# A change to a kernel

A Trainium2 kernel in Tile. Each change is traced through the code before it is run; then its result is given, and at the end why.

## The inputs

From the reference program:

~~~python
D_MODEL = 1024
BATCH = 1
SEQ = 2048
DEPTH = 2
GRID_W = 64
CTX_LEN = 256
HEAD_DIM = 64
BLOCK_Q = 128
ROPE_THETA = 10000.0
EPS = 1e-6
NEG_INF = -1e30
A_HEADS = 8
A_KV_HEADS = 2
B_HEADS = 8
NA_ROWS = 8
NA_COLS = 16
C_HEADS = 4
D_HEADS = 8
D_KV_HEADS = 2
D_WINDOW = 128
MIX_EVEN = (A_HEADS + B_HEADS) * HEAD_DIM
MIX_ODD = C_HEADS * 2 * HEAD_DIM + D_HEADS * HEAD_DIM
EVEN_SPLITS = (A_HEADS * HEAD_DIM, A_KV_HEADS * HEAD_DIM, A_KV_HEADS * HEAD_DIM,
               B_HEADS * HEAD_DIM, B_HEADS * HEAD_DIM, B_HEADS * HEAD_DIM, MIX_EVEN)
ODD_SPLITS = (C_HEADS * 2 * HEAD_DIM, C_HEADS * 2 * HEAD_DIM, C_HEADS * 2 * HEAD_DIM,
              D_HEADS * HEAD_DIM, D_KV_HEADS * HEAD_DIM, D_KV_HEADS * HEAD_DIM, MIX_ODD)
IN_EVEN = sum(EVEN_SPLITS)
IN_ODD = sum(ODD_SPLITS)
N_EVEN = (DEPTH + 1) // 2
N_ODD = DEPTH // 2
SCALE = HEAD_DIM ** -0.5
kernel_name = 'hybrid_prefix_dit_block'
_drawn_inputs = setup_inputs
def setup_inputs(seed: int = 0) -> dict:
    key = jax.random.key(seed)
    ks = jax.random.split(key, 17)
    f32 = jnp.float32
    def nrm(k, shape, s):
        return jax.random.normal(k, shape, f32) * s
    return {
        'x': nrm(ks[0], (BATCH, SEQ, D_MODEL), 1.0),
        'c': nrm(ks[1], (BATCH, D_MODEL), 1.0),
        'ctx': nrm(ks[2], (BATCH, CTX_LEN, D_MODEL), 1.0),
        'c_ctx': nrm(ks[3], (D_MODEL,), 1.0),
        'w_mod': nrm(ks[4], (DEPTH, D_MODEL, 3 * D_MODEL), 0.5 * D_MODEL ** -0.5),
        'b_mod': nrm(ks[5], (DEPTH, 3 * D_MODEL), 0.02),
        'w_in_even': nrm(ks[6], (N_EVEN, D_MODEL, IN_EVEN), D_MODEL ** -0.5),
        'w_out_even': nrm(ks[7], (N_EVEN, MIX_EVEN, D_MODEL), MIX_EVEN ** -0.5),
        'a_q_norm': 1.0 + nrm(ks[8], (N_EVEN, HEAD_DIM), 0.02),
        'a_k_norm': 1.0 + nrm(ks[9], (N_EVEN, HEAD_DIM), 0.02),
        'b_rpb': nrm(ks[10], (N_EVEN, B_HEADS, 2 * NA_ROWS - 1, 2 * NA_COLS - 1), 0.1),
        'w_in_odd': nrm(ks[11], (N_ODD, D_MODEL, IN_ODD), D_MODEL ** -0.5),
        'w_out_odd': nrm(ks[12], (N_ODD, MIX_ODD, D_MODEL), MIX_ODD ** -0.5),
        'c_lambda': nrm(ks[13], (N_ODD, 4, HEAD_DIM), 0.1),
        'c_subln': 1.0 + nrm(ks[14], (N_ODD, 2 * HEAD_DIM), 0.02),
        'd_sinks': nrm(ks[15], (N_ODD, D_HEADS), 0.5),
        'final_norm': 1.0 + nrm(ks[16], (D_MODEL,), 0.02),
    }
def setup_inputs(seed=0):
    import zlib
    import numpy as np
    out = dict(_drawn_inputs(seed))
    spreads = {}
    factors = {'ctx': 3.459,
     'b_mod': 4.96,
     'a_q_norm': 8.0,
     'a_k_norm': 8.0,
     'b_rpb': 42.059,
     'c_lambda': 8.0,
     'c_subln': 37.469,
     'd_sinks': 64.0,
     'final_norm': 8.107}
    for name, (base, spread) in spreads.items():
        noise = np.random.default_rng([zlib.crc32(name.encode()), seed]).standard_normal(out[name].shape)
        drawn = base * np.exp(spread * noise) if base else spread * noise
        out[name] = jnp.asarray(drawn.astype(out[name].dtype))
    for name, factor in factors.items():
        out[name] = (out[name] * factor).astype(out[name].dtype)
    return out
~~~

## The kernel

This version passes the check below. Parts that the changes do not touch are left out, as marked.

~~~python
import math
from contextlib import ExitStack
import concourse.bass as bass
import concourse.tile as tile
from concourse import mybir
from concourse.masks import make_identity
F32 = mybir.dt.float32
F16 = mybir.dt.float16
AF = mybir.ActivationFunctionType
ALU = mybir.AluOpType
AX = mybir.AxisListType
PSUM = bass.MemoryType.PSUM
DRAM = bass.MemoryType.DRAM
P = 128
DM = 1024
NLAT = 2048
NCTX = 256
NTOK = NLAT + NCTX
NT = NTOK // P
NPAIR = NT // 2
HD = 64
NIN = 3328
EPS = 1e-6
# ... lines 24 to 26 left out
LAM0 = 0.8 - 0.6 * math.exp(-0.3)
PIECES = [(0, 1024), (1024, 1024), (2048, 256)]
class Build:
# ... lines 30 to 39 left out
    paced = ((0, 8), (1, 4))
    mbufs = 4
    lead = 1
    hbufs = 4
    earlyA = 1000
    mp0 = 9
    mrate = 3
# ... lines 47 to 55 stand in the diff
    pin = False
    boost = 60
    pbufs = 3
    lvec = ()
    def __init__(self, ctx, nc, tc, I, out):
        self.ctx, self.nc, self.tc, self.I, self.out = ctx, nc, tc, I, out
        self.flip = 0
        self.consts()
    def pool(self, stack, name, bufs=1, space=None, side="left"):
        kw = {} if space is None else {"space": space}
        if space is None:
            kw["side"] = side
        if space != DRAM:
            kw["reuse_waits"] = "tile"
        return stack.enter_context(self.tc.tile_pool(name=name, bufs=bufs, **kw))
    def mm(self, out, l, r, s=True, e=True, skip=False):
        return self.nc.tensor.matmul(out=out, lhsT=l, rhs=r, start=s, stop=e, skip_group_check=skip)
    def consts(self):
        nc, I = self.nc, self.I
        cp = self.cp = self.pool(self.ctx, "const")
        dp = self.dp = self.pool(self.ctx, "scratch", space=DRAM)
        self.idf = cp.tile([P, P], F32, name="idf")
# ... lines 78 to 80 left out
        self.ones = cp.tile([P, P], F32, name="ones")
        nc.vector.memset(self.ones, 1.0)
        self.sel = cp.tile([P, 4], F32, name="sel")
# ... lines 84 to 86 left out
        self.mhalf = cp.tile([P, 32], F32, name="mhalf")
        nc.vector.memset(self.mhalf, -0.5)
        self.lnp = cp.tile([P, 1], F32, name="lnp")
        nc.vector.memset(self.lnp, LNP)
        self.mod = [cp.tile([P, 24, 2], F32, name=f"mod{l}") for l in range(2)]
        self.sc = [cp.tile([P, 2, 8], F32, name=f"sc{l}") for l in range(2)]
# ... lines 93 to 100 stand in the diff
        self.G = [dp.tile([NTOK, DM], F32, name=f"G{l}") for l in range(2)]
        self.y = [dp.tile([NTOK, DM], F32, name=f"y{l}") for l in range(2)]
        self.x1 = [dp.tile([256, DM], F32, name=f"x1_{p}") for p in range(NPAIR)]
    def small(self, name, w=1):
        return self.smp.tile([P, w], F32, name=name, tag=f"s{w}_{name}")
    def powm(self, out, in_, w):
        self.nc.gpsimd.tensor_tensor(out=out, in0=in_, in1=self.mhalf[:, :w], op=ALU.pow)
    def cvecs(self, sp):
        nc, I = self.nc, self.I
        cc = sp.tile([16, P], F32, name="cc")
        nc.sync.dma_start(out=cc[0:8], in_=I["c"].rearrange("o (k p) -> (o k) p", p=P))
        nc.sync.dma_start(out=cc[8:16], in_=I["c_ctx"].rearrange("(k p) -> k p", p=P))
# ... lines 113 to 116 left out
        ps = self.ptr.tile([P, 512], F32, name="ptr")
# ... lines 118 to 126 left out
    def mod_cols(self, l, j, wp, on_pe):
        nc = self.nc
        wt = wp.tile([P, 8, 256], F32, name="wmod")
# ... lines 130 to 148 left out
        ps = pool[0].tile([P, 512], F32, name=pool[1])
# ... lines 150 to 157 left out
        bias = self.bT[:, 24 * l + 2 * j:24 * l + 2 * j + 2].unsqueeze(2).broadcast_to([P, 2, 2])
# ... lines 159 to 172 left out
        rs = self.small("hrs")
# ... lines 174 to 178 left out
    def norm_from_sum(self, part, norm, rnorm, pool="ptr"):
        nc = self.nc
        ps = getattr(self, pool).tile([P, 512], F32, name=pool)
# ... lines 182 to 186 left out
    def rows(self, src, p, t):
        return src[(2 * p + t) * P:(2 * p + t + 1) * P, :]
    def src_rows(self, l, p, t):
        if l:
            return self.x1[p][t * P:(t + 1) * P, :]
        if p < NPAIR - 1:
            return self.I["x"][0, (2 * p + t) * P:(2 * p + t + 1) * P, :]
        return self.I["ctx"][0, t * P:(t + 1) * P, :]
# ... lines 195 to 203 left out
        ss = self.small("ss", 2) if n == 1 else self.small("ss4", 4)
# ... lines 205 to 218 left out
        rs = self.small("xrs", 2)
# ... lines 220 to 229 left out
                ps2 = self.pS.tile([P, 1024], F32, name="pS")
            ps = ps2[:, kk * 512:kk * 512 + 512] if kk < 2 else self.pT.tile([P, 512], F32, name="pT")
# ... lines 232 to 254 left out
        st = self.wst.tile([P, 8, ncol], F32, name="wst")
        self.wload = nc.sync.dma_start(out=st, in_=src.rearrange("(k p) j -> p k j", p=P))
        tiles = [wp.tile([P, 2, ncol], F16, name=f"{tag}", tag=tag) for _ in range(8)]
# ... lines 258 to 263 left out
        rs = self.small("wrs")
# ... lines 265 to 271 left out
        self.F[key] = norm
        return tiles
    def project(self, hT, W, pin):
        ps = self.pmm.tile([P, 512], F32, name="pmm")
# ... lines 276 to 302 left out
        C = self.rope_c[:, 2 * p:2 * p + 2].unsqueeze(2).broadcast_to([P, 2, nh, HD])
# ... lines 304 to 317 left out
        src = ps[:, :].rearrange("p (t x) -> p t x", t=2)[:, :, :nh * HD].rearrange("p t (h d) -> p t h d", d=HD)
        if rope and p < NPAIR - 1:
            src = self.rope(src, p, nh, nc.vector, nc.vector)[:, :, :nh]
        HL = self.tp.tile([P, 2, 4, 2, HD], F16, name="HL")
# ... lines 322 to 326 left out
        for sv, hv, lv in views:
# ... lines 328 to 331 left out
        src = ps[:, :].rearrange("p (t x) -> p t x", t=2)[:, :, :nh * HD].rearrange("p t (h d) -> p t h d", d=HD)
# ... lines 333 to 339 left out
        rs = self.small("rsq", 8)
# ... lines 341 to 349 left out
        HL = self.tp.tile([P, 2, 4, 2, HD], F16, name="HL")
        nc.scalar.copy(out=HL[:, :, :nh, 0], in_=xr)
# ... lines 352 to 371 left out
        src = ps[:, :].rearrange("p (t x) -> p t x", t=2)[:, :, c0:c0 + nh * d].rearrange("p t (h d) -> p h t d", d=d)
# ... lines 373 to 389 left out
    def col(self, name, w=1):
        return self.cp.tile([P, w], F32, name=name)
    def hf(self, l, key, c, name, extra=None):
        nc = self.nc
        t = self.col(name)
        nc.vector.tensor_scalar(out=t, in0=self.F[key], scalar1=self.hn[l], scalar2=c, op0=ALU.mult, op1=ALU.mult)
        if extra is not None:
            nc.vector.tensor_tensor(out=t, in0=t, in1=extra, op=ALU.mult)
        return t
    def pv(self, O, H, L, v, first, last, skip=False):
# ... lines 400 to 402 left out
    def t_block(self, Q, qs, segs, parts, tiles, nadd, add, esc, out, sink=None):
        nc = self.nc
        n = len(tiles)
        S = self.pS.tile([P, 1024], F32, name="pS")
# ... lines 407 to 409 left out
        for j, (c, w, bias) in enumerate(parts):
# ... lines 411 to 438 left out
        a, c0 = nadd * P, 0
        for part in (tiles[:min(nadd, 4)], tiles[min(nadd, 4):]):
            if not part:
                continue
            T = self.pT.tile([P, 512], F32, name="pT")
# ... lines 444 to 456 left out
        H = self.ap.tile([P, 896], F16, name="Ph", bufs=3)
        L = self.ap.tile([P, 896], F16, name="Pl", bufs=3)
        nc.scalar.copy(out=H[:, :n * P], in_=Sb[:, :n * P])
        nc.gpsimd.tensor_tensor(out=L[:, :n * P], in0=Sb[:, :n * P], in1=H[:, :n * P], op=ALU.subtract)
        yield
        O = self.pO.tile([P, 512], F32, name="pO")
# ... lines 463 to 552 left out
    def b_head(self, h, esc, esc8):
        nc = self.nc
        K = self.load_kq(0, 18 + h, "K")
        Q = self.load_kq(0, 10 + h, "Q")
        V = self.load_v(self.v64[0], 2 + h)
        UE, UI, VE, VI = self.b_bias(h, esc8)
        yb = self.yp.tile([P, NT, HD], F32, name="yb")
        cs, ct = self.segs(K, NLAT, 0, 256), self.tiles(K, V, (16, 17))
# ... lines 561 to 606 left out
        K, V = KV
        h = 4 * g + hq
        Q = self.load_kq(1, 16 + h, "Q")
# ... lines 610 to 627 left out
        def turn():
            if len(q) >= 1 and q[-1]:
                next(q[-1][0])
            if len(q) >= 2 and q[-2]:
                next(q[-2][0])
            yield True
            if len(q) >= self.depth:
                b = q.pop(0)
                if b:
                    for _ in b[0]:
                        pass
                    for f in b[1]:
                        f()
                yield True
        for blk, after in blocks:
# ... lines 643 to 665 left out
            mx = self.smf.tile([P, 5], F32, name="mx")
            for j in range(5):
                c, n = j * 512, min(512, NTOK - j * 512)
                ps = self.pM.tile([P, 512], F32, name="pM")
# ... lines 670 to 679 left out
        pz = self.pM.tile([P, 512], F32, name="pM")
# ... lines 681 to 689 left out
        S = self.pSs[1].tile([P, 1024], F32, name="pS")
        for j, kt in enumerate(kts):
# ... lines 692 to 696 left out
        H = self.wp.tile([P, 1024], F16, name="H", bufs=self.lag + 2)
        L = self.wp.tile([P, 1024], F16, name="L", bufs=self.lag + 2)
        nc.scalar.copy(out=H[:, :n], in_=Pm[:, :n])
        eng = nc.vector if g in self.lvec else nc.gpsimd
        eng.tensor_tensor(out=L[:, :n], in0=Pm[:, :n], in1=H[:, :n], op=ALU.subtract)
        return kts, H, L
    def r_values(self, kts, H, L, Ov, V, d):
        for j, kt in enumerate(kts):
# ... lines 705 to 727 left out
        def values():
            u, g, args, V = pend.pop(0)
            if g == 0:
                o = self.pO.tile([P, 512], F32, name="pO")
                self.Ov = o.rearrange("p (t x) -> p t x", t=2)
            self.r_values(*args, self.Ov, V, d)
            if g == 4:
                with self.tc.high_priority(offset=self.boost):
                    finish(u, self.Ov)
# ... lines 737 to 766 left out
            return self.pM.tile([P, 512], F32, name="pM")
        return self.pX.tile([P, 512], F32, name="pX")
    def out_pair(self, l, p, y2, W, gate, ks=range(8), src=None, xos=None, dst=None, base=0, maxima=None):
        nc = self.nc
        ks = list(ks)
        c0, c1 = (ks[0] - base) * P, (ks[-1] + 1 - base) * P
# ... lines 773 to 824 left out
        self.xos = out
# ... lines 826 to 828 left out
        ss = self.small("fss")
        nc.scalar.activation(out=junk, in_=xo, func=AF.Square, accum_out=ss)
        nc.vector.tensor_scalar(out=ss, in0=ss, scalar1=1.0 / DM, scalar2=EPS, op0=ALU.mult, op1=ALU.add)
        rs = self.small("frs")
# ... lines 833 to 835 left out
    def bcast(self, src, n, name, pool):
        t = pool.tile([P, n], F32, name=name)
        self.nc.sync.dma_start(out=t, in_=bass.AP(tensor=src.tensor, offset=src.offset, ap=[[0, P], [1, n]]))
        return t
    def layer_front(self, l, stack):
        nc, I = self.nc, self.I
# ... lines 842 to 855 left out
        xns, W = {}, None
# ... lines 857 to 878 left out
        for ci, (name, c0) in enumerate(chunks):
# ... lines 880 to 944 left out
            if ci == (2 if l == 0 else 0):
                mods.drain()
# ... lines 947 to 969 left out
        self.wst = self.pool(s, f"wst{l}", 1)
# ... lines 971 to 979 left out
        side = ("left", "right")[l]
# ... lines 981 to 988 left out
    def esc(self, name, l, kq, kk):
        nc = self.nc
        e = self.hf(l, kq, 0.125 * 2.0 ** -30, f"esc_{name}", self.F[kk])
        nc.vector.tensor_tensor(out=e, in0=e, in1=self.hn[l], op=ALU.mult)
        n = self.col(f"nesc_{name}")
        nc.vector.tensor_scalar(out=n, in0=e, scalar1=T15, scalar2=None, op0=ALU.mult)
        r = self.col(f"resc_{name}")
        nc.vector.reciprocal(out=r, in_=n)
        nc.vector.tensor_scalar(out=r, in0=r, scalar1=-1.0, scalar2=None, op0=ALU.mult)
        return e, None, r, n
# ... lines 999 to 1011 left out
        for _ in attn:
            pass
    def dense_kv(self, l, unit, vsrc, h, pool, w, tag):
        nc = self.nc
        KH = pool.tile([P, NTOK], F16, name=f"KH{tag}")
        KL = pool.tile([65, NTOK], F16, name=f"KL{tag}")
        nc.sync.dma_start(out=KH[0:64], in_=self.qk[l][unit, 0:64])
        nc.sync.dma_start(out=KH[64:128], in_=self.qk[l][unit, 0:64])
        nc.sync.dma_start(out=KL[0:64], in_=self.qk[l][unit, 64:128])
        nc.gpsimd.memset(KL[64:65], T15)
        if vsrc is None:
            return KH, KL
        V = pool.tile([P, NT, w], F16, name=f"V{tag}")
        nc.sync.dma_start(out=V, in_=vsrc[h])
        return KH, KL, V
    def layer0(self):
        nc, I = self.nc, self.I
        with ExitStack() as s:
# ... lines 1030 to 1072 left out
            def attn():
                self.attn_pools(0, s)
                self.bp = self.pool(s, "bias")
                self.cxp = self.pool(s, "cx", 2)
                self.mask_e = self.bp.tile([P, 2, 64], F32, name="mask_e")
                nc.sync.dma_start(out=self.mask_e, in_=I["mask_e"])
                self.b_tables()
                yield True
                yield from self.pipeline(blocks())
            self.interleave(self.layer_front(0, s), attn(), done, "vb0", self.rate0)
# ... lines 1083 to 1093 stand in the diff
            def prep():
                with ExitStack() as s2:
                    self.wst = self.pool(s2, "wstA", 2)
                    yield from self.out_weights(0, wo)
                for a in range(2):
                    gates[a] = yield from self.gate_row(0, a, wo, f"gate0{a}")
            filler.add(prep())
            def x0(p):
                return lambda t: self.src_rows(0, p, t)
            def x1(p):
                return lambda t: self.src_rows(1, p, t)
            def context():
                yc = [self.yp.tile([P, DM], F32, name=f"ya{t}") for t in range(2)]
# ... lines 1107 to 1112 left out
            def front(u):
                return self.r_front(0, u[1], u[0], kvs(u[1] // 4)[0])
            def back(u):
                qb, h = u
                if h == 0:
                    ya = [self.yp.tile([P, DM], F32, name=f"ya{t}") for t in range(2)]
                    cur[qb] = ya
                    for t in range(2):
                        gl = self.gp.tile([P, DM], F32, name=f"gl{t}")
# ... lines 1122 to 1127 left out
                    for t in range(2):
                        nc.vector.memset(ams[qb][t][:, 3:4], 1e-30)
                        nc.vector.tensor_reduce(out=ams[qb][t][:, 2:3], in_=ya[t][:, 512:1024], op=ALU.max, axis=AX.X,
                                                apply_absolute_value=True)
                return kvs(h // 4) + (self.escA,)
            def finish(u, O):
# ... lines 1134 to 1145 left out
                if h == 7 and qb == 7:
                    filler.drain()
# ... lines 1148 to 1156 left out
            filler.drain()
# ... lines 1158 to 1163 left out
    def out_src(self, l, k, n=1):
        return self.I["w_out_even" if l == 0 else "w_out_odd"][0][k * P:(k + n) * P]
    def out_norm(self, l):
# ... lines 1167 to 1169 left out
            t = self.wst.tile([P, 8, 256], F32, name="wst").rearrange("p k j -> p (k j)").rearrange("p (k j) -> p k j", k=2)
# ... lines 1171 to 1177 left out
        rs = self.small("wrs")
        self.F[f"wo{l}"] = self.col(f"F_wo{l}")
        self.norm_from_sum(s1, self.F[f"wo{l}"], rs)
        self.wsc = self.col(f"wsc_wo{l}")
        nc.vector.tensor_scalar(out=self.wsc, in0=rs, scalar1=T15, scalar2=None, op0=ALU.mult)
        self.gsc = self.col(f"gsc{l}")
        nc.vector.tensor_scalar(out=self.gsc, in0=self.F[f"wo{l}"], scalar1=2.0 ** -29, scalar2=None, op0=ALU.mult)
        yield
    def out_weights(self, l, wo):
        nc = self.nc
        self.W = [wo.tile([P, 2, DM], F16, name=f"wo{k}") for k in range(8)]
        for k in range(8):
            t = self.wst.tile([P, DM], F32, name="wst")
            nc.sync.dma_start(out=t, in_=self.out_src(l, k))
            i = nc.scalar.activation(out=self.W[k][:, 0], in_=t, func=AF.Copy, scale=self.wsc)
            j = nc.vector.scalar_tensor_tensor(out=self.W[k][:, 1], in0=t, scalar=self.wsc, in1=self.W[k][:, 0],
                                               op0=ALU.mult, op1=ALU.subtract)
            self.tc.keep_in_program_order(i)
            self.tc.keep_in_program_order(j)
            yield
    def gate_row(self, l, which, pool, name):
        nc = self.nc
        g = pool.tile([P, DM], F32, name=name)
        for hf in range(2):
            ps = self.pX.tile([P, 512], F32, name="pX")
            for k in range(4):
                c = self.mod[l][:, 16 + hf * 4 + k, which:which + 1]
                self.mm(ps[:, k * P:(k + 1) * P], c.broadcast_to([P, P]), self.idf)
# ... lines 1206 to 1233 stand in the diff
        self.zi = 0
        return wo, kv
    def layer1(self):
        nc, I = self.nc, self.I
        with ExitStack() as s:
            self.front_pools(1, s)
            self.sub = self.bcast(I["c_subln"], 128, "subln", self.cp)
            nc.vector.tensor_scalar(out=self.sub, in0=self.sub, scalar1=(1.0 - LAM0) * math.sqrt(P), scalar2=None, op0=ALU.mult)
            done = set()
            def blocks():
                for g in range(2):
                    assert f"qd{g}" in done
                    e = self.esc(f"d{g}", 1, f"1qd{g}", "1kvd")
                    K, V = self.load_kq(1, 24 + g, "K"), self.load_v(self.v64[1], g)
                    for hq in range(4):
                        yield from self.d_head(g, hq, (K, V), e)
            def attn():
# ... lines 1251 to 1253 left out
                nc.sync.dma_start(out=self.mask_d, in_=I["mask_d"])
                self.sinks = self.bcast(I["d_sinks"], 8, "sinks", bp)
                self.mask_t = self.kp.tile([P, 256], F32, name="mask_t")
                nc.sync.dma_start(out=self.mask_t, in_=I["mask_t"])
                yield True
                yield from self.pipeline(blocks())
            self.interleave(self.layer_front(1, s), attn(), done, "qd0", self.rate1)
# ... lines 1261 to 1368 stand in the diff
    def add(self, g):
        self.q.append(g)
    def step(self):
        while self.q:
            try:
                next(self.q[0])
                return
            except StopIteration:
                self.q.pop(0)
    def drain(self):
        while self.q:
            self.step()
def dit_block(nc, tc, I, out, upto=9, dbg=None):
# ... lines 1382 to 1391 left out
def position_tables():
# ... lines 1393 to 1396 left out
    ar = (t // 64).astype(f)[:, None] * inv
    ac = (t % 64).astype(f)[:, None] * inv
    rc = np.concatenate([np.cos(ar), np.cos(ar), np.cos(ac), np.cos(ac)], 1).astype(f)
    rs = np.concatenate([-np.sin(ar), np.sin(ar), -np.sin(ac), np.sin(ac)], 1).astype(f)
    lay = lambda a: np.ascontiguousarray(a.reshape(16, P, HD).transpose(1, 0, 2))
    c = np.arange(64)
    c0 = np.clip(c - 8, 0, 48)
    kc = np.arange(64)
# ... lines 1405 to 1420 left out
    I = {n: nc.dram_tensor(n, a.shape, mybir.dt.from_np(a.dtype), kind="ExternalInput").ap() for n, a in arrays.items()}
# ... lines 1422 to 1426 left out
~~~

## The check

Each version is built for the chip and then run in the instruction-level simulator with its race detector on. The run must end, and the outputs must be finite and agree with the reference within bounds. A version can fail by a data race, a semaphore race, a deadlock, NaN or inf, wrong values, a read of memory that it has not written, or a refusal by the build. The simulator fills memory that was never written with NaN and refuses most reads of bytes that still belong to an earlier tile. Tile gives a tile its slot at its first write; tiles of one tag take their slots in the order in which the code first writes them, while other ready work may be reordered; a deadlock over slots is found when the kernel is built.

## Change 1, to the kernel above

~~~diff
--- before.py
+++ after.py
@@ -47,9 +47,6 @@
     xat = 3
     wat = 3
     dvec = ()
-    rateC = 0.55
-    rateE = 2.0
-    rateF = 3.6
     cxh = 7
     order0 = "qb0 kb0 vb0 qb1 kb1 vb1 qa0 z2 qa1 kva z3 z0 z1"
     lag = 3
@@ -93,8 +90,10 @@
         self.sh = [cp.tile([P, 2, 8], F32, name=f"sh{l}") for l in range(2)]
         self.hn = [cp.tile([P, 1], F32, name=f"hn{l}") for l in range(2)]
         self.F = {}
-        self.rope_c = cp.tile([P, 16, HD], F32, name="rope_c")
-        self.rope_s = cp.tile([P, 16, HD], F32, name="rope_s")
+        self.rs = ExitStack()
+        rp = self.pool(self.rs, "rope")
+        self.rope_c = rp.tile([P, 16, HD], F32, name="rope_c")
+        self.rope_s = rp.tile([P, 16, HD], F32, name="rope_s")
         self.qk = [dp.tile([26 if l else 26, P, NTOK], F16, name=f"qk{l}") for l in range(2)]
         self.v64 = [dp.tile([10 if l == 0 else 2, P, NT, 129], F16, name=f"v64_{l}") for l in range(2)]
         self.vC = dp.tile([4, P, NT, 257], F16, name="vC")
@@ -1083,11 +1082,11 @@
         if self.upto == 1:
             return
         with ExitStack() as s:
-            wo, kv = self.back_pools("A", s)
+            wo, kv = self.back_pools(s)
             K = {}
             def kvs(g):
                 if g not in K:
-                    K[g] = self.dense_kv(0, 8 + g, self.v64[0], g, kv[0], 129, g)
+                    K[g] = self.dense_kv(0, 8 + g, self.v64[0], g, kv, 129, g)
                 return K[g]
             filler = Filler()
             gates = [None, None]
@@ -1206,28 +1205,22 @@
             nc.scalar.activation(out=g[:, hf * 512:(hf + 1) * 512], in_=ps, func=AF.Copy, scale=self.gsc)
             yield
         return g
-    def back_pools(self, tag, s):
-        nc, q = self.nc, {}
-        for n in (("M", "S0", "S1"), ("S1", "M", "S0"))[tag == "C"]:
-            q[n] = self.pool(s, f"p{n}{tag}", 2 if n == "M" else 1, PSUM)
-        self.pM, self.pSs = q["M"], [q["S0"], q["S1"]]
-        self.pX = self.pool(s, f"pX{tag}", 1, PSUM)
-        self.pO = self.pool(s, f"pO{tag}", 1, PSUM)
-        wo = self.pool(s, f"wo{tag}")
-        self.op = self.pool(s, f"o{tag}", 2)
-        if tag == "A":
-            self.smp = self.pool(s, f"sm{tag}", 6)
-        self.yp = self.pool(s, f"y{tag}", 2)
-        self.gp = self.pool(s, f"g{tag}", 2)
-        self.qp = self.pool(s, f"q{tag}", 4, side="right")
-        zp = self.pool(s, f"z{tag}", side="right")
-        self.smf = self.pool(s, f"smf{tag}", 6, side="right")
-        if tag == "C":
-            self.smp = self.pool(s, f"sm{tag}", 6, side="right")
-        kv = [self.pool(s, f"kv{tag}", side="right")]
-        self.wp = self.pool(s, f"wk{tag}", 3, side="right")
-        if tag == "C":
-            kv.append(self.pool(s, f"kv{tag}2", side="right"))
+    def back_pools(self, s):
+        nc = self.nc
+        self.pM = self.pool(s, "pMA", 2, PSUM)
+        self.pSs = [self.pool(s, f"pS{i}A", 1, PSUM) for i in range(2)]
+        self.pX = self.pool(s, "pXA", 1, PSUM)
+        self.pO = self.pool(s, "pOA", 1, PSUM)
+        wo = self.pool(s, "woA")
+        self.op = self.pool(s, "oA", 2)
+        self.smp = self.pool(s, "smA", 6)
+        self.yp = self.pool(s, "yA", 2)
+        self.gp = self.pool(s, "gA", 2)
+        self.qp = self.pool(s, "qA", 4, side="right")
+        zp = self.pool(s, "zA", side="right")
+        self.smf = self.pool(s, "smfA", 6, side="right")
+        kv = self.pool(s, "kvA", side="right")
+        self.wp = self.pool(s, "wkA", 3, side="right")
         self.Z = [zp.tile([P, 65], F16, name=f"Z{i}") for i in range(4)]
         for z in self.Z:
             nc.gpsimd.memset(z, 0.0)
@@ -1261,108 +1254,402 @@
         if self.upto == 3:
             return
         with ExitStack() as s:
-            wo, kv = self.back_pools("C", s)
-            lv = self.bcast(I["c_lambda"], 256, "lv", self.cp)
-            lp = self.small("lp", 2)
-            pr = self.cp.tile([P, 2, 64], F32, name="lpr")
-            lv4 = lv.rearrange("p (a b d) -> p a b d", a=2, b=2)
-            nc.vector.tensor_tensor(out=pr, in0=lv4[:, :, 0], in1=lv4[:, :, 1], op=ALU.mult)
-            nc.vector.tensor_reduce(out=lp, in_=pr, op=ALU.add, axis=AX.X)
-            le = self.small("le", 2)
-            nc.scalar.activation(out=le, in_=lp, func=AF.Exp)
-            lam = self.col("lam")
-            nc.vector.tensor_tensor(out=lam, in0=le[:, 1:2], in1=le[:, 0:1], op=ALU.subtract)
-            nc.vector.tensor_scalar(out=lam, in0=lam, scalar1=-LAM0, scalar2=None, op0=ALU.add)
-            epc = []
+            self.rs.close()
+            DiffAttention(self, s).run()
+class Pinned:
+    def __init__(self, tc, eng):
+        self.tc, self.eng = tc, eng
+    def __getattr__(self, name):
+        f = getattr(self.eng, name)
+        def g(*args, **kw):
+            return self.tc.keep_in_program_order(f(*args, **kw))
+        return g
+class DiffAttention:
+    W0, W1 = 1024, 1280
+    CH = ((0, 0, 1024), (1, 0, 768), (1, 768, 1280))
+    START = 8
+    def __init__(self, b, s):
+        self.b, self.tc, self.I = b, b.tc, b.I
+        nc = self.nc = b.nc
+        self.pe, self.dve, self.act, self.pl, self.sp = (Pinned(b.tc, e) for e in
+                                                         (nc.tensor, nc.vector, nc.scalar, nc.gpsimd, nc.sync))
+        pool = lambda *a, **k: b.pool(s, *a, **k)
+        self.pSa = pool("pSaC", 1, PSUM)
+        self.pSb = pool("pSbC", 1, PSUM)
+        self.pTr = pool("pTrC", 1, PSUM)
+        b.pX = self.pX = pool("pXC", 1, PSUM)
+        self.pO = pool("pOC", 1, PSUM)
+        self.wo = pool("woC")
+        self.op = pool("oC", 2)
+        self.smp = b.smp = pool("smC", 6, side="right")
+        self.qp = pool("qC", 4, side="right")
+        self.kv = [pool(f"kvC{i}", side="right") for i in range(2)]
+        self.wp = pool("wkC", 2, side="right")
+        b.wst = pool("wstC", 2)
+        self.consts()
+    def small(self, name, w=1):
+        return self.b.small(name, w)
+    def mm(self, out, l, r, start, stop):
+        self.pe.matmul(out=out, lhsT=l, rhs=r, start=start, stop=stop)
+    def consts(self):
+        nc, I, b = self.nc, self.I, self.b
+        lv = b.bcast(I["c_lambda"], 256, "lv", b.cp)
+        lp = self.small("lp", 2)
+        pr = b.cp.tile([P, 2, 64], F32, name="lpr")
+        lv4 = lv.rearrange("p (a b d) -> p a b d", a=2, b=2)
+        nc.vector.tensor_tensor(out=pr, in0=lv4[:, :, 0], in1=lv4[:, :, 1], op=ALU.mult)
+        nc.vector.tensor_reduce(out=lp, in_=pr, op=ALU.add, axis=AX.X)
+        le = self.small("le", 2)
+        nc.scalar.activation(out=le, in_=lp, func=AF.Exp)
+        self.nlam = b.col("nlam")
+        nc.vector.tensor_tensor(out=self.nlam, in0=le[:, 1:2], in1=le[:, 0:1], op=ALU.subtract)
+        nc.vector.tensor_scalar(out=self.nlam, in0=self.nlam, scalar1=-LAM0, scalar2=None, op0=ALU.add)
+        self.sh0 = b.col("csh0")
+        nc.vector.tensor_reduce(out=self.sh0, in_=lp, op=ALU.max, axis=AX.X)
+        nc.vector.tensor_scalar(out=self.sh0, in0=self.sh0, scalar1=0.0, scalar2=-1.0, op0=ALU.max, op1=ALU.mult)
+        nc.vector.tensor_scalar(out=self.sh0, in0=self.sh0, scalar1=math.log(8.0), scalar2=None, op0=ALU.add)
+        self.epc, self.escs = [], []
+        for i in range(2):
+            t = b.hf(1, f"1vc{i}", 2.0 ** -15, f"isv{i}")
+            nc.vector.reciprocal(out=t, in_=t)
+            e = b.col(f"epc{i}")
+            nc.vector.tensor_scalar(out=e, in0=t, scalar1=math.sqrt(P * EPS), scalar2=None, op0=ALU.mult)
+            self.epc.append(e)
+            e = b.hf(1, f"1qc{i}", 0.125 * 2.0 ** -30, f"esc_c{i}", b.F[f"1kc{i}"])
+            nc.vector.tensor_tensor(out=e, in0=e, in1=b.hn[1], op=ALU.mult)
+            n = b.col(f"nesc_c{i}")
+            nc.vector.tensor_scalar(out=n, in0=e, scalar1=-1.0, scalar2=None, op0=ALU.mult)
+            self.escs.append((e, n))
+        self.fn = b.bcast(I["final_norm"], DM, "fn", self.wo)
+        nc.vector.tensor_scalar(out=b.gsc, in0=b.gsc, scalar1=2.0 ** 14, scalar2=None, op0=ALU.mult)
+        self.x2 = [b.dp.tile([256, DM], F32, name=f"x2_{p}") for p in range(8)]
+    def keys(self, h):
+        r = {}
+        for m in (1, 0):
+            K = []
+            for part, n in ((slice(0, 64), "H"), (slice(64, 128), "L")):
+                t = self.kv[h % 2].tile([P, NTOK], F16, name=f"K{n}{m}")
+                for i in range(2):
+                    self.nc.sync.dma_start(out=t[64 * i:64 * i + 64], in_=self.b.qk[1][8 + 2 * h + m, part])
+                K.append(t)
+            r[m] = K
+        self.K[h] = r
+    def vals(self, h):
+        V = self.wp.tile([P, NT, 257], F16, name=f"V{h % 2}", bufs=1)
+        self.nc.sync.dma_start(out=V, in_=self.b.vC[h])
+        self.V[h] = V
+    def queries(self, n):
+        if n < 64:
+            h, qt = self.units[n]
+            for m in (1, 0):
+                q = self.qp.tile([P, P], F16, name=f"Q{m}")
+                self.nc.sync.dma_start(out=q, in_=self.b.qk[1][2 * h + m, :, qt * P:(qt + 1) * P])
+                self.Q[m, n] = q
+    def scores(self, s, i):
+        if s >= 128:
+            return
+        n, m = s // 2, 1 - s % 2
+        w = (self.W0, self.W1)[i]
+        S = (self.pSa, self.pSb)[i].tile([P, (1024, 1536)[i]], F32, name=("pSa", "pSb")[i])
+        self.S[s, i] = S
+        KH, KL = self.K[self.units[n][0]][m]
+        for c in range(0, w, 512):
+            x = min(512, w - c)
+            k = slice(i * self.W0 + c, i * self.W0 + c + x)
+            self.mm(S[:, c:c + x], self.Q[m, n], KH[:, k], True, False)
+            self.mm(S[:, c:c + x], self.Q[m, n], KL[:, k], False, True)
+    def maxima(self, s, i):
+        if s >= 128:
+            return
+        if i == 0:
+            self.mx[s] = self.small("mx", 2)
+        mx = self.mx[s]
+        self.dve.tensor_reduce(out=mx[:, i:i + 1], in_=self.S[s, i][:, :(self.W0, self.W1)[i]], op=ALU.max, axis=AX.X)
+        if i == 1:
+            nesc = self.escs[self.units[s // 2][0] // 2][1]
+            nb = self.nb[s] = self.small("cnb")
+            self.dve.tensor_scalar(out=nb, in0=mx[:, 0:1], scalar1=mx[:, 1:2], scalar2=nesc, op0=ALU.max, op1=ALU.mult)
+            if s % 2:
+                self.dve.tensor_scalar(out=nb, in0=nb, scalar1=self.sh0, scalar2=None, op0=ALU.add)
+            del self.mx[s]
+    def exps(self, s, i):
+        if s >= 128:
+            return
+        n, m = s // 2, 1 - s % 2
+        w = (self.W0, self.W1)[i]
+        if i == 0:
+            self.ss[m, n] = self.small(f"cs{m}", 2)
+        E = self.E[m, n, i] = self.wp.tile([P, w], F32, name=f"E{m}{i}", bufs=1 if (m, i) == (0, 0) else 2)
+        self.act.activation(out=E, in_=self.S.pop((s, i))[:, :w], func=AF.Exp, scale=self.escs[self.units[n][0] // 2][0],
+                            bias=self.nb[s], accum_out=self.ss[m, n][:, i:i + 1])
+    def ratio(self, s):
+        n = s // 2
+        if s >= 128:
+            return
+        if s % 2 == 0:
+            r, ss = self.small("cr"), self.ss[1, n]
+            self.dve.tensor_scalar(out=r, in0=ss[:, 0:1], scalar1=ss[:, 1:2], scalar2=None, op0=ALU.add)
+            self.dve.reciprocal(out=r, in_=r)
+            self.pl.tensor_scalar(out=r, in0=r, scalar1=self.nlam, scalar2=None, op0=ALU.mult)
+            self.r[n] = r
+        else:
+            rho, ss = self.small("rho"), self.ss[0, n]
+            self.dve.tensor_scalar(out=rho, in0=ss[:, 0:1], scalar1=ss[:, 1:2], scalar2=self.r.pop(n), op0=ALU.add, op1=ALU.mult)
+            self.rho[n] = rho
+    def combine(self, n, c):
+        if not 0 <= n < 64:
+            return
+        i, c0, c1 = self.CH[c]
+        E1, E0 = self.E[1, n, i], self.E[0, n, i]
+        self.dve.scalar_tensor_tensor(out=E1[:, c0:c1], in0=E1[:, c0:c1], scalar=self.rho[n], in1=E0[:, c0:c1],
+                                      op0=ALU.mult, op1=ALU.add)
+    def halves(self, n, c):
+        if not 0 <= n < 64:
+            return
+        if c == 0:
+            self.HL[n] = [self.wp.tile([P, NT, P], F16, name=x) for x in ("HT", "LT")]
+        i, c0, c1 = self.CH[c]
+        D = self.E[1, n, i][:, c0:c1]
+        k0 = (i * self.W0 + c0) // P
+        H = self.wp.tile([P, 1024], F16, name="H")
+        L = self.wp.tile([P, 1024], F16, name="L")
+        w = c1 - c0
+        self.act.copy(out=H[:, :w], in_=D)
+        self.pl.tensor_tensor(out=L[:, :w], in0=D, in1=H[:, :w], op=ALU.subtract)
+        for x, t in zip((H, L), self.HL[n]):
+            self.sp.dma_start_transpose(out=t[:, k0:k0 + w // P], in_=x[:, :w])
+    def turn(self, n):
+        if not 0 <= n < 64:
+            return
+        i, c0, c1 = self.CH[2]
+        D = self.E[1, n, i]
+        ps = self.tr[n] = self.pTr.tile([P, 512], F32, name="pTr")
+        for j in range(4):
+            self.pe.transpose(out=ps[:, j * P:(j + 1) * P], in_=D[:, c0 + j * P:c0 + (j + 1) * P], identity=self.b.idf)
+    def turned(self, n, i):
+        if not 0 <= n < 64:
+            return
+        HT, LT = self.HL[n]
+        pv = self.tr[n].rearrange("p (k x) -> p k x", x=P)
+        if i == 0:
+            self.act.copy(out=HT[:, 14:18], in_=pv)
+        else:
+            self.dve.tensor_tensor(out=LT[:, 14:18], in0=pv, in1=HT[:, 14:18], op=ALU.subtract)
+            del self.tr[n]
+    def values(self, n, k0, k1):
+        if not 0 <= n < 64:
+            return
+        if k0 == 0:
+            self.O[n] = self.pO.tile([P, 512], F32, name="pO")[:, 0:P]
+        O, (HT, LT), V = self.O[n], self.HL[n], self.V[self.units[n][0]]
+        for kt in range(k0, k1):
+            self.mm(O, HT[:, kt], V[:, kt, P:2 * P], kt == 0, False)
+            self.mm(O, HT[:, kt], V[:, kt, 0:P], False, False)
+            self.mm(O, LT[:, kt], V[:, kt, P:2 * P], False, kt == NT - 1)
+    def tail(self, n, i):
+        if not 0 <= n < 64:
+            return
+        h, qt = self.units[n]
+        if i == 0:
+            y = self.yc[n] = self.wp.tile([P, P], F32, name="yc")
+            self.act.copy(out=y, in_=self.O.pop(n))
+        elif i == 1:
+            y = self.yc[n]
+            ss, sg, rs = self.small("css"), self.small("csg"), self.small("crs")
+            jk = self.wp.tile([P, P], F32, name="cj", bufs=1)
+            self.act.activation(out=jk, in_=y, func=AF.Square, accum_out=ss)
+            s0 = self.ss[0, n]
+            self.pl.tensor_scalar(out=sg, in0=s0[:, 0:1], scalar1=s0[:, 1:2], scalar2=self.epc[h // 2], op0=ALU.add, op1=ALU.mult)
+            self.pl.tensor_tensor(out=sg, in0=sg, in1=sg, op=ALU.mult)
+            self.pl.tensor_tensor(out=ss, in0=ss, in1=sg, op=ALU.add)
+            self.pl.tensor_tensor(out=rs, in0=ss, in1=self.b.mhalf[:, :1], op=ALU.pow)
+            self.rs[n] = rs
+        else:
+            y = self.yc.pop(n)
+            self.act.activation(out=y, in_=y, func=AF.Copy, scale=self.rs.pop(n))
+            self.sp.dma_start(out=self.b.y[1][qt * P:(qt + 1) * P, h * P:(h + 1) * P], in_=y)
+    def part(self, s, x):
+        if (s - x) % 4 or s - x < self.START:
+            return
+        j = (s - x) // 4
+        d = s - x < 76
+        j = (s - x - self.START) // 4 if d else (s - x - 76) // 4
+        if j >= 16 or j < 0:
+            return
+        return self.parts.setdefault((d, j), {}), d, j
+    def p_load(self, s):
+        p = self.part(s + 2, 0)
+        if p:
+            p, d, j = p
+            c = slice(512, 1024) if d else slice(0, 512)
+            rows = slice(j * P, (j + 1) * P)
+            p["y"] = self.op.tile([P, 512], F32, name="py")
+            p["g"] = self.op.tile([P, 512], F32, name="pg", bufs=1)
+            self.sp.dma_start(out=p["y"], in_=self.b.y[1][rows, c])
+            self.sp.dma_start(out=p["g"], in_=self.b.G[1][rows, c])
+        p = self.part(s, 0)
+        if p:
+            p, d, j = p
+            p["x"] = self.op.tile([P, DM], F32, name="px")
+            self.sp.dma_start(out=p["x"], in_=self.b.src_rows(1, j // 2, j % 2) if d else self.x2[j // 2][j % 2 * P:j % 2 * P + P, :])
+    def p_gate(self, s):
+        p = self.part(s + 1, 0)
+        if p:
+            p = p[0]
+            self.pl.tensor_tensor(out=p["y"], in0=p["y"], in1=p.pop("g"), op=ALU.mult)
+    def p_max(self, s):
+        p = self.part(s, 0)
+        if p:
+            p = p[0]
+            p["am"], p["ar"] = self.small("am"), self.small("ar")
+            self.dve.tensor_reduce(out=p["am"], in_=p["y"], op=ALU.max, axis=AX.X, apply_absolute_value=True)
+            self.dve.tensor_scalar(out=p["am"], in0=p["am"], scalar1=1e-30, scalar2=2.0 ** -14, op0=ALU.max, op1=ALU.mult)
+            self.dve.reciprocal(out=p["ar"], in_=p["am"])
+    def p_halves(self, s):
+        p = self.part(s, 0)
+        if p:
+            p = p[0]
+            H = self.op.tile([P, 512], F16, name="pH", bufs=1)
+            L = self.op.tile([P, 512], F16, name="pL", bufs=1)
+            p["T"] = self.op.tile([P, 2, 4, P], F16, name="pT")
+            self.act.activation(out=p["y"], in_=p["y"], func=AF.Copy, scale=p["ar"])
+            self.act.copy(out=H, in_=p["y"])
+            self.pl.tensor_tensor(out=L, in0=p["y"], in1=H, op=ALU.subtract)
+            self.sp.dma_start_transpose(out=p["T"][:, 0], in_=H)
+            p["L"] = L
+    def p_turn(self, s):
+        p = self.part(s, 1)
+        if p:
+            self.sp.dma_start_transpose(out=p[0]["T"][:, 1], in_=p[0].pop("L"))
+    def p_mm(self, s, ks):
+        for hf in range(2):
+            p = self.part(s, 2 + 2 * hf)
+            if not p:
+                continue
+            p, d, j = p
+            if ks[0] == 0:
+                p["ps"] = self.pX.tile([P, 512], F32, name="pX")
+            cs = slice(hf * 512, (hf + 1) * 512)
+            for k in ks:
+                W, T = self.b.W[k + 4 * d], p["T"]
+                self.mm(p["ps"], T[:, 0, k], W[:, 0, cs], k == 0, False)
+                self.mm(p["ps"], T[:, 0, k], W[:, 1, cs], False, False)
+                self.mm(p["ps"], T[:, 1, k], W[:, 0, cs], False, k == 3)
+    def p_add(self, s):
+        for hf in range(2):
+            p = self.part(s, 3 + 2 * hf)
+            if not p:
+                continue
+            p, d, j = p
+            cs = slice(hf * 512, (hf + 1) * 512)
+            t = self.op.tile([P, 512], F32, name="pt")
+            self.dve.scalar_tensor_tensor(out=t, in0=p.pop("ps"), scalar=p["am"], in1=self.gate[:, cs], op0=ALU.mult, op1=ALU.mult)
+            self.pl.tensor_tensor(out=p["x"][:, cs], in0=p["x"][:, cs], in1=t, op=ALU.add)
+            if hf and d:
+                self.sp.dma_start(out=self.x2[j // 2][j % 2 * P:j % 2 * P + P, :], in_=p["x"])
+    def p_norm(self, s):
+        p = self.part(s, 6)
+        if p and not p[1]:
+            p = p[0]
+            jk = self.op.tile([P, DM], F16, name="pj", bufs=1)
+            ss, rs = self.small("fss"), self.small("frs")
+            self.act.activation(out=jk, in_=p["x"], func=AF.Square, accum_out=ss)
+            self.pl.tensor_scalar(out=ss, in0=ss, scalar1=1.0 / DM, scalar2=EPS, op0=ALU.mult, op1=ALU.add)
+            self.pl.tensor_tensor(out=rs, in0=ss, in1=self.b.mhalf[:, :1], op=ALU.pow)
+            p["rs"] = rs
+        p = self.part(s, 7)
+        if p and not p[1]:
+            p, d, j = p
+            self.act.activation(out=p["x"], in_=p["x"], func=AF.Copy, scale=p["rs"])
+            self.pl.tensor_tensor(out=p["x"], in0=p["x"], in1=self.fn, op=ALU.mult)
+            self.sp.dma_start(out=self.b.out[0, j * P:(j + 1) * P, :], in_=p["x"])
+    def weights(self, s):
+        b = self.b
+        if s == 0:
+            b.W = [self.wo.tile([P, 2, DM], F16, name=f"wo{k}") for k in range(8)]
+            self.gate = self.wo.tile([P, DM], F32, name="gate1")
+            self.wt = {}
+        for k in ((0, 1) if s == 0 else (s + 1,)):
+            if k < 8:
+                self.wt[k] = b.wst.tile([P, DM], F32, name="wst")
+                self.sp.dma_start(out=self.wt[k], in_=b.out_src(1, (k + 4) % 8))
+        if 1 <= s < 9:
+            k = (s - 1 + 4) % 8
+            t = self.wt.pop(s - 1)
+            self.act.activation(out=b.W[k][:, 0], in_=t, func=AF.Copy, scale=b.wsc)
+            self.dve.scalar_tensor_tensor(out=b.W[k][:, 1], in0=t, scalar=b.wsc, in1=b.W[k][:, 0], op0=ALU.mult, op1=ALU.subtract)
+    def gates(self, s):
+        if s in (2, 4):
+            hf = s // 2 - 1
+            ps = self.pX.tile([P, 512], F32, name="pX")
+            for k in range(4):
+                c = self.b.mod[1][:, 16 + hf * 4 + k, 0:1]
+                self.mm(ps[:, k * P:(k + 1) * P], c.broadcast_to([P, P]), self.b.idf, True, True)
+            self.gps = ps
+        if s in (3, 5):
+            hf = s // 2 - 1
+            self.act.activation(out=self.gate[:, hf * 512:(hf + 1) * 512], in_=self.gps, func=AF.Copy, scale=self.b.gsc)
+    def run(self):
+        self.units = [(h, qt) for h in range(2) for qt in range(16)] + [(h, qt) for qt in range(16) for h in (2, 3)]
+        self.K, self.V, self.Q, self.S, self.E, self.HL, self.O = {}, {}, {}, {}, {}, {}, {}
+        self.mx, self.nb, self.ss, self.r, self.rho, self.tr, self.yc, self.rs, self.parts = ({} for _ in range(9))
+        self.keys(0)
+        for n in range(3):
+            self.queries(n)
+        self.vals(0)
+        with self.tc.high_priority(offset=1000):
             for i in range(2):
-                t = self.hf(1, f"1vc{i}", 2.0 ** -15, f"isv{i}")
-                nc.vector.reciprocal(out=t, in_=t)
-                e = self.col(f"epc{i}")
-                nc.vector.tensor_scalar(out=e, in0=t, scalar1=t, scalar2=P * EPS, op0=ALU.mult, op1=ALU.mult)
-                epc.append(e)
-            escs = [self.esc(f"c{i}", 1, f"1qc{i}", f"1kc{i}") for i in range(2)]
-            K = {}
-            def kvs(h):
-                if h not in K:
-                    K[h] = [self.dense_kv(1, 8 + 2 * h + m, None, 0, kv[h % 2], 0, m) for m in range(2)]
-                    V = kv[h % 2].tile([P, NT, 257], F16, name="V")
-                    nc.sync.dma_start(out=V, in_=self.vC[h])
-                    K[h].append(V)
-                return K[h]
-            filler = Filler()
-            gate = [None]
-            def prep():
-                self.fn = self.bcast(I["final_norm"], DM, "fn", wo)
-                with ExitStack() as s2:
-                    self.wst = self.pool(s2, "wstC", 2)
-                    yield from self.out_weights(1, wo)
-                gate[0] = yield from self.gate_row(1, 0, wo, "gate1")
-            filler.add(prep())
-            o0s = {}
-            lasty = []
-            def front(u):
-                h, qb, m = u
-                return self.r_front(1, 2 * h + m, qb, kvs(h)[m][0])
-            def back(u):
-                h, qb, m = u
-                ks = kvs(h)
-                return ks[m] + (ks[2], escs[h // 2])
-            def finish(u, O):
-                h, qb, m = u
-                r = self.small("r", 2)
-                nc.vector.reciprocal(out=r, in_=O[:, :, 128])
-                if m == 1:
-                    o0 = self.wp.tile([P, 2, P], F32, name="o0")
-                    for t in range(2):
-                        nc.vector.tensor_scalar(out=o0[:, t], in0=O[:, t, 0:128], scalar1=r[:, t:t + 1], scalar2=lam,
-                                                op0=ALU.mult, op1=ALU.mult)
-                    o0s[0] = o0
-                    return
-                o0 = o0s[0]
-                yc = self.wp.tile([P, 2, P], F32, name="yc")
-                ss = self.small("css", 2)
-                jk = self.wp.tile([P, P], F16, name="cj")
-                for t in range(2):
-                    nc.vector.scalar_tensor_tensor(out=yc[:, t], in0=O[:, t, 0:128], scalar=r[:, t:t + 1],
-                                                   in1=o0[:, t], op0=ALU.mult, op1=ALU.add)
-                    nc.scalar.activation(out=jk, in_=yc[:, t], func=AF.Square, accum_out=ss[:, t:t + 1])
-                nc.gpsimd.tensor_scalar(out=ss, in0=ss, scalar1=epc[h // 2], scalar2=None, op0=ALU.add)
-                rs = self.small("crs", 2)
-                self.powm(rs, ss, 2)
-                if h == 3 and qb == 7:
-                    filler.drain()
-                    ys, gl = lasty
-                    for t in range(2):
-                        nc.vector.scalar_tensor_tensor(out=ys[t][:, 384:512], in0=yc[:, t], scalar=rs[:, t:t + 1],
-                                                       in1=gl[t][:, 384:512], op0=ALU.mult, op1=ALU.mult)
-                    filler.add(self.out_pair(1, qb, ys, self.W, lambda: gate[0], range(3, 4), None, self.xos, "out"))
-                    return
-                for t in range(2):
-                    nc.scalar.activation(out=yc[:, t], in_=yc[:, t], func=AF.Copy, scale=rs[:, t:t + 1])
-                nc.sync.dma_start(out=self.y[1][qb * 256:(qb + 1) * 256, h * P:(h + 1) * P]
-                                  .rearrange("(t q) d -> q t d", t=2), in_=yc)
-                if h == 3:
-                    filler.add(part(qb, 0, 4, lambda t: self.x2[qb][t * P:(t + 1) * P, :], "out"))
-                if h == 3 and qb == 6:
-                    filler.add(part(7, 0, 3, lambda t: self.x2[7][t * P:(t + 1) * P, :], None))
-            def part(qb, k0, k1, src, dst):
-                c = slice(k0 // 4 * 512, k0 // 4 * 512 + 512)
-                n = (k1 - k0) * P
-                ys = [self.yp.tile([P, 512], F32, name=f"ya{t}") for t in range(2)]
-                gl = [self.gp.tile([P, 512], F32, name=f"gl{t}") for t in range(2)]
-                for t in range(2):
-                    nc.sync.dma_start(out=ys[t][:, :n], in_=self.rows(self.y[1], qb, t)[:, k0 * P:k1 * P])
-                    nc.sync.dma_start(out=gl[t], in_=self.rows(self.G[1], qb, t)[:, c])
-                    nc.gpsimd.tensor_tensor(out=ys[t][:, :n], in0=ys[t][:, :n], in1=gl[t][:, :n], op=ALU.mult)
-                lasty[:] = [ys, gl]
-                yield from self.out_pair(1, qb, ys, self.W, lambda: gate[0], range(k0, k1), src, None, dst, k0 // 4 * 4)
-            self.x2 = [self.dp.tile([256, DM], F32, name=f"x2_{p}") for p in range(8)]
-            for qb in range(8):
-                filler.add(part(qb, 4, 8, lambda t, qb=qb: self.src_rows(1, qb, t),
-                                lambda t, qb=qb: self.x2[qb][t * P:(t + 1) * P, :]))
-            self.r_phase([(h, qb, m) for h in range(4) for qb in range(8) for m in (1, 0)], front, back, finish, 128,
-                         ((filler, lambda n: self.rateC if n < 48 else self.rateE if n < 62 else self.rateF),))
-            filler.drain()
+                self.scores(0, i)
+                self.maxima(0, i)
+        for s in range(150):
+            n, odd = s // 2, s % 2
+            if s < 128 and not odd:
+                self.queries(n + 3)
+                if n == 4:
+                    self.keys(1)
+                if n == 8:
+                    self.vals(1)
+                if n in (18, 32):
+                    self.keys(2 + n // 32)
+                if n in (20, 34):
+                    self.vals(2 + n // 33)
+            self.exps(s, 0)
+            self.scores(s + 1, 0)
+            self.exps(s, 1)
+            self.p_load(s)
+            self.weights(s)
+            if not odd:
+                self.combine(n - 1, 0)
+                self.p_max(s)
+                self.turned(n - 2, 0)
+                self.tail(n - 3, 0)
+                self.halves(n - 1, 0)
+                self.tail(n - 3, 1)
+                self.p_halves(s)
+                self.p_mm(s, (0,))
+            else:
+                self.combine(n - 1, 1)
+                self.combine(n - 1, 2)
+                self.p_add(s)
+                self.tail(n - 3, 2)
+                self.halves(n - 1, 1)
+                self.p_turn(s)
+                self.values(n - 2, 6, 10)
+            self.p_gate(s)
+            self.p_norm(s)
+            self.gates(s)
+            self.maxima(s + 1, 0)
+            self.scores(s + 1, 1)
+            self.ratio(s)
+            if not odd:
+                self.turned(n - 2, 1)
+            self.maxima(s + 1, 1)
+            if not odd:
+                self.p_mm(s, (1, 2, 3))
+                self.values(n - 2, 0, 6)
+            else:
+                self.values(n - 2, 10, 18)
+                self.turn(n - 1)
 class Filler:
     def __init__(self):
         self.q = []
~~~

### Trace

Step 1. Hunks in order.
- `rateC/E/F` are removed.
- `rope_c`/`rope_s` (4096 B each) move to pool `rope` on ExitStack `self.rs`.
- `back_pools(s)` loses its tag; `kv` becomes a plain pool.
- layer 1's second half becomes `self.rs.close()` plus `DiffAttention`. It has new PSUM tags pSa, pSb, pTr, pX, pO; SBUF pools woC, oC, smC, qC, kvC0/1, wkC, wstC; and a 150-step pinned schedule.

Step 2. PSUM. `pSaC` holds [P,1024] F32 = 2 banks. `pSbC` holds 1536 columns = 3 banks, of which 1280 are used in pieces 512, 512, 256. pTr, pX and pO take one each: 2+3+1+1+1 = 8. Every matmul stays in one bank. Groups that stay open over several matmuls have their own bank, so one `start` cannot clear another open group's bits (the Trainium skill, PSUM: `first_mm` clears the whole 2 KiB bank).

Step 3. SBUF bytes per partition.
- wo: 8*4096 + gate 4096 + fn 4096 = 40960.
- op: py 4096, pg 2048, px 8192, pH+pL 2048, pT 4096, pt 4096, pj 2048 = 26624.
- wst 8192; q 2*4*256 = 2048; kv 8*4608 = 36864.
- wk: V 2*9252 = 18504; E 8192+10240+10240+4096 = 32768; HT/LT 18432; H/L 8192; yc 1024; cj 512: 79432.
- smalls: 15 tags*6*32 = 2880.

The sum is 197000 of about 212992, leaving some 16 KB for const. Printed const tiles (idf, ones, lv, lpr, subln, mod, columns) come to a few KB. The full total cannot be formed because const lines are left out, but the margin is not thin.

Step 4. Does closing `rope` break stack order or cut off a reader? The `with` holding `front_pools(1, s)` has ended, and the new stack opens no pool before `self.rs.close()`. Readers of `rope_c` sit in the fronts. Whether `dit_block` opens a pool after rope is left out.

Step 5. Score operands. `Q` is [128,128]: rows 0-63 and 64-127 of `qk`, high and low. `KH` carries the high half twice and `KL` the low half twice, so the two matmuls give (qh+ql)(kh+kl). `mx` of both parts, `op0=max, op1=mult` with `nesc=-e`, gives bias -e*max. The old T15 bias row is not needed.

Step 6. Schedule, s=0. `scores(0,·)` and `maxima(0,·)` come first; then `exps(0,0)` pops S[0,0], and `scores(1,0)` takes the pSa slot. `exps(0,1)` precedes `scores(1,1)`. `nb[1]` is complete after `maxima(1,1)`, before `exps(1,0)`. At s=127, `scores(128)` returns, and so does every guard at 128.

Step 7. Middle trip, unit n. E1 is written at s=2n and E0 at 2n+1; `rho` at 2n+1. `combine(n,0)` and `halves(n,0)` run at 2n+2; `combine(n,1)`, `combine(n,2)`, `halves(n,1)` and `turn(n)` at 2n+3; `turned` at 2n+4. `values(n,0,6)` is at 2n+4; (6,10) and (10,18) at 2n+5; `tail` at 2n+6, 2n+6, 2n+7. Chunk 0 fills k 0-7, chunk 1 fills 8-13, and the turned part fills 14-17: all 18 are written before their reads.

Step 8. Slots under pinned order.
- E00 has one buffer: read by `combine(n,0)` at 2n+2, rewritten at 2n+3.
- E11 has two: E[1,n+2,1] is written at 2n+4, after the last read at 2n+3.
- HT of n+2 is written at 2n+6, after `values(n)` at 2n+5.
- pO: `tail(n,0)` at 2n+6 stands before `values(n+1,0,6)`. pTr: `turn(n+1)` at 2n+5 follows `turned(n,1)` at 2n+4.
- `ss[0,n]` is read at 2n+6 with n+1 and n+2 live, of 6 buffers.

Step 9. Can wst deadlock? At s=1 the load of k=2 is written before the readers of `wt[0]`, with 2 buffers. The SP DMA then waits for ACT and DVE. Those need `exps(1)`, whose Q and K loads come earlier in program text, and no later pinned SP instruction. No cycle forms. s=2..6 repeat this; `wt.pop(7)` is at s=8.

Step 10. Keys and values. `keys(2)` at n=18 overwrites K[0], last used by scores(31). `keys(3)` at n=32 (s=64) follows scores(63), and K[3] is first used by `scores(66)` at step 65. `vals(2)` at n=20 follows values(15) in n=17; `vals(3)` at n=34 follows values(31) at n=33, ahead of values(33) at n=35. `2 + 20//33` = 2 and `2 + 34//33` = 3. Q: four live units, four buffers.

Step 11. Output parts. d parts start at s=8+4j, the others at 76+4j; j=16 returns None. W[4..7] are written at s=1..4, before `p_mm` at s=10; W[0..3] by s=8. Is y ready for the second group? Head 3, tile j is unit 33+2j; its DMA is at s=73+4j, the load at 74+4j. x2[j] is stored at 13+4j and read at 76+4j. pX: hf 0 at +2/+3, hf 1 at +4/+5, next part at +6. The gates use pX at 2..5 only. Last norm: 136+7 = 143 < 150.

Step 12. Arithmetic. D = E0 + rho*E1 with rho = s0*nlam/s1 is s0 times the wanted difference. RMS normalisation removes s0, with eps as (s0*epc)², and `epc` now uses sqrt(P*EPS). Can D overflow F16? `sh0` = log 8 - max(lp,0) bounds s0 by 8*2304*e^-M and |nlam| by about e^M+0.36, so |D| stays below about 25100. The smallest useful rho is near 8/2304, and the high-low pair keeps about 1e-5. `gsc`*2^14 is matched by `am`*2^-14. `pj` in F16 holds x²: inf needs |x|≥256, and the residual should stay in tens.

Step 13. Layout of `vC`: the code takes columns P:2P as high, 0:P as low, and 256 is unused. The writer is left out. The old `O[:, :, 128]` as the sum fits high+ones standing at 128:257.

Step 14. Operand rules. GpSimd touches only SBUF (E, H, L, ss, x, t). DVE reads one PSUM tensor per instruction. DMA transposes are F16 and all on SP, one stream, as the Trainium skill's DMA page requires for concurrent transposes.

Step 15. No fault follows. The riskiest access is the single-buffered E00, closed by `combine(n - 1, 0)` preceding the next odd `exps`. What remains open is the unseen `vC` layout and const space. A pass is forecast.

Verdict before the run: it passes the check (chance of passing: 77 in 100).

### Result

The version passed the check.

## Why change 1 passed

A near version deadlocked:

~~~text
DeadlockException: Deadlock detected!
Tile px_57058 (needed by I-57061, InstDMACopy from kernel.py::1265) is waiting for a slot of tag 'px' (without tag= or offset=, a tile's tag is its name) of pool 'oC' (bufs=2); all of that tag's slots are held by px_56398, px_56712.
Tile Q1_57576 (needed by I-57577, InstDMACopy from kernel.py::1346) is waiting for a slot of tag 'Q1' (without tag= or offset=, a tile's tag is its name) of pool 'qC' (bufs=4); all of that tag's slots are held by Q1_56866, Q1_57042, Q1_57221, Q1_57397.
[cut]
~~~

From that version to this one:

~~~diff
--- before.py
+++ after.py
@@ -1486,7 +1486,10 @@
             p["y"] = self.op.tile([P, 512], F32, name="py")
             p["g"] = self.op.tile([P, 512], F32, name="pg", bufs=1)
-            p["x"] = self.op.tile([P, DM], F32, name="px")
             self.sp.dma_start(out=p["y"], in_=self.b.y[1][rows, c])
             self.sp.dma_start(out=p["g"], in_=self.b.G[1][rows, c])
+        p = self.part(s, 0)
+        if p:
+            p, d, j = p
+            p["x"] = self.op.tile([P, DM], F32, name="px")
             self.sp.dma_start(out=p["x"], in_=self.b.src_rows(1, j // 2, j % 2) if d else self.x2[j // 2][j % 2 * P:j % 2 * P + P, :])
     def p_gate(self, s):
~~~

The easiest place to break is tag `px`, two slots on the pinned SP queue. In the second group (`d` false), `p_norm` stores part j at step 83+4j. `p_load` takes the tile under `p = self.part(s, 0)`, at 76+4j, so part j+2 loads at 84+4j, behind the store that frees part j's slot. In the first group the store is at 13+4j and the load of j+2 at 16+4j.

The near version took `px` under `part(s + 2, 0)`, two steps sooner. Its first group still fits: part j+2 at 14+4j, after 13+4j. In the second, part 2 loads at 82, while part 0 is stored at 83 and part 1 at 87. Both use `self.sp`, whose `keep_in_program_order` keeps the load ahead of the store it needs. That matches px_57058 waiting while px_56398 and px_56712 hold both slots; which parts these ids are is likely, not printed. The Q1 wait is likely downstream: the score matmuls that would free a Q slot stand behind the stall.

The deciding rule comes from the code and the message: a pinned instruction cannot wait for a slot that only an instruction kept behind it in its queue frees. Being a build-time deadlock, it gives no program for a chip.

The trace in hindsight. The forecast was right. Steps 7 to 11 carry it, but none counts the slots of `px`, the tag that decides it. Step 11 has every number needed except the reload at 84+4j against the store at 83+4j, and step 15 names E00 as riskiest instead. The D bound near 25100 and the step numbers recount correctly; the byte sum of 197000 leaves out the padding of the two V tiles to 32 bytes, 56 in all. Step 13 guessed the `vC` layout from a left-out writer; steps 3 and 4 left const space and pools in `dit_block` open, and step 12 estimated the sizes of rho and the residual. The pass settles layout, space and pool order for this build, and the values for the tested inputs only.

To carry over. When a hand-pinned schedule moves a load earlier, compare for each tag the step of the load that reuses a slot with the step of the last access that frees it, separately for every variant whose tail is longer.
